# A change to a kernel

A Trainium2 kernel in raw Bass. Each change is traced through the code before it is run; then its result is given, and at the end why.

## The inputs

From the reference program:

~~~python
D_MODEL = 1024
BATCH = 1
SEQ = 512
DEPTH = 2
HEAD_DIM = 64
QBLOCK = 128
N_A = 8
N_B = 8
N_B_KV = 2
WINDOW = 128
N_C = 8
N_IDX = 8
D_IDX = 32
TOPK_MAX = 256
N_D = 8
Q_LORA = 256
KV_LORA = 128
QK_NOPE = 64
QK_ROPE = 32
V_DIM = 64
ROPE_THETA = 10000.0
REL_BUCKETS = 32
REL_MAX_EXACT = 16
REL_MAX_DIST = 128
REL_SLOTS = N_B + N_C
D_FF = 4 * D_MODEL
EPS = 1e-6
EVEN_SIZES = (N_A * HEAD_DIM, N_A * HEAD_DIM, N_A * HEAD_DIM, N_A,
              N_B * HEAD_DIM, N_B_KV * HEAD_DIM, N_B_KV * HEAD_DIM)
EVEN_IN = sum(EVEN_SIZES)
EVEN_OUT = N_A * HEAD_DIM + N_B * HEAD_DIM
ODD_SIZES = (N_C * HEAD_DIM, HEAD_DIM, HEAD_DIM,
             N_IDX * D_IDX, D_IDX, N_IDX,
             Q_LORA, KV_LORA, QK_ROPE)
ODD_IN = sum(ODD_SIZES)
ODD_OUT = N_C * HEAD_DIM + N_D * V_DIM
kernel_name = "hybrid_fox_swa_dsa_mla_trunk"
_drawn_inputs = setup_inputs
def setup_inputs(seed: int = 0) -> dict:
    key = jax.random.key(seed)
    ks = jax.random.split(key, 20)
    NE = (DEPTH + 1) // 2
    NO = DEPTH // 2
    f32 = jnp.float32
    def nrm(k, shape, fan_in):
        return jax.random.normal(k, shape, f32) * (fan_in ** -0.5)
    def gain(k, shape):
        return 1.0 + 0.02 * jax.random.normal(k, shape, f32)
    return {
        "x": jax.random.normal(ks[0], (BATCH, SEQ, D_MODEL), f32),
        "norm_mix_e": gain(ks[1], (NE, D_MODEL)),
        "w_in_e": nrm(ks[2], (NE, D_MODEL, EVEN_IN), D_MODEL),
        "b_forget": 2.0 + 0.5 * jax.random.normal(ks[3], (NE, N_A), f32),
        "sink_logits": 0.5 * jax.random.normal(ks[4], (NE, N_B), f32),
        "w_out_e": nrm(ks[5], (NE, EVEN_OUT, D_MODEL), EVEN_OUT),
        "norm_mix_o": gain(ks[6], (NO, D_MODEL)),
        "w_in_o": nrm(ks[7], (NO, D_MODEL, ODD_IN), D_MODEL),
        "norm_cq": gain(ks[8], (NO, Q_LORA)),
        "norm_ckv": gain(ks[9], (NO, KV_LORA)),
        "w_uq": nrm(ks[10], (NO, Q_LORA, N_D * (QK_NOPE + QK_ROPE)), Q_LORA),
        "w_ukv": nrm(ks[11], (NO, KV_LORA, N_D * (QK_NOPE + V_DIM)), KV_LORA),
        "w_out_o": nrm(ks[12], (NO, ODD_OUT, D_MODEL), ODD_OUT),
        "norm_mlp": gain(ks[13], (DEPTH, D_MODEL)),
        "w_mlp1": nrm(ks[14], (DEPTH, D_MODEL, D_FF), D_MODEL),
        "w_mlp2": nrm(ks[15], (DEPTH, D_FF, D_MODEL), D_FF),
        "rel_bias": 0.5 * jax.random.normal(ks[16], (REL_BUCKETS, REL_SLOTS), f32),
        "norm_final": gain(ks[17], (D_MODEL,)),
    }
def setup_inputs(seed=0):
    import zlib
    import numpy as np
    out = dict(_drawn_inputs(seed))
    spreads = {}
    factors = {'norm_mix_e': 4.436,
     'sink_logits': 8.0,
     'norm_mix_o': 5.97,
     'norm_cq': 8.0,
     'norm_ckv': 8.0,
     'norm_final': 2.868}
    for name, (base, spread) in spreads.items():
        noise = np.random.default_rng([zlib.crc32(name.encode()), seed]).standard_normal(out[name].shape)
        drawn = base * np.exp(spread * noise) if base else spread * noise
        out[name] = __import__('jax').numpy.asarray(drawn.astype(out[name].dtype))
    for name, factor in factors.items():
        out[name] = (out[name] * factor).astype(out[name].dtype)
    return out
~~~

## The kernel

This version passes the check below. Parts that the changes do not touch are left out, as marked.

~~~python
from contextlib import ExitStack
import numpy as np
import concourse.bass as bass
from concourse import mybir
F32 = mybir.dt.float32
F32R = mybir.dt.float32r
BF16 = mybir.dt.bfloat16
ALU = mybir.AluOpType
ACT = mybir.ActivationFunctionType
AX = mybir.AxisListType
P = 128
D = 1024
KT = D // P
S = 512
# ... lines 15 to 113 left out
PRODUCTS = ((A11, "z", True, 0, "x", (0, 0)), (S1, "v", True, 1, "x", (1, 1)), (S2, "z", False, 2, "x", (0, 1)),
# ... lines 115 to 120 left out
def trunk(nc, x, norm_mix_e, w_in_e, b_forget, sink_logits, w_out_e, norm_mix_o, w_in_o, norm_cq, norm_ckv,
          w_uq, w_ukv, w_out_o, norm_mlp, w_mlp1, w_mlp2, rel_bias, norm_final,
          c_onehot, c_fixed, c_rope, out):
    with ExitStack() as ctx:
# ... lines 125 to 128 left out
        bank = [ctx.enter_context(nc.psum_tensor(f"bank{i}", [P, 512], F32)) for i in range(8)]
# ... lines 130 to 132 left out
        ones = sb("ones", [P, P])
# ... lines 134 to 244 left out
        x_turned = sem("x_turned")
        x_copied_a = sem("x_copied_a")
        x_copied_v = sem("x_copied_v")
# ... lines 248 to 414 left out
        def pt_bank_of(j, i):
            banks = [b for _, b, _, _, _ in pt_parts(j)]
# ... lines 417 to 501 left out
        def _(sp):
# ... lines 503 to 551 left out
                    if g + 1 < FAST:
                        load_first_quarters(layer, g + 1)
                        sp.wait_ge(quarter_lo, HALVES * (G + 1))
                        load_quarter(layer, g + 1, "z", 1, 1)
                load_first(layer, n0, FAST, range(2, KT))
                if layer == 0:
                    sp.wait_ge(combo_lo, PARTS * FAST)
                    sp.wait_ge(quarters_made, 8 * FAST)
                    sp.dma_start(uq_raw, w_uq[0].rearrange("(k p) n -> p k n", p=P)).then_inc(low_loaded, 16)
                    sp.dma_start(ukv_raw, w_ukv[0]).then_inc(low_loaded, 16)
                w2 = w_mlp2[layer].rearrange("(g k p) n -> g p k n", p=P, k=KT)
                for m in range(KT):
                    n = n0 + KT * (FAST + 1) + m
                    sp.wait_ge(w_hi, n - 1)
                    sp.wait_ge(w_lo, n - 1)
                    dst = raw[:, n % 2, :].rearrange("p (k n) -> p k n", k=KT)
                    sp.dma_start(dst, w2[FAST, :, :, P * m:P * (m + 1)]).then_inc(raw_loaded[n % 2], 16)
            def load_strip(j):
                slot, h = j % 2, j % NH
                if attention(j - 2) in "BC":
                    sp.wait_ge(max_ready, banks_before(j - 1))
                rows, width = (skew_b, 2 * W) if attention(j) == "B" else (skew_c, S)
                pitch = rows.shape[2]
                src = rows[h, 0:1, P - 1:P]
                src = bass.AP(src.tensor, src.offset, [[pitch - 1, P], [1, width]])
                sp.dma_start(strip_raw[:, slot, 0:width], src).then_inc(strip_loaded[slot], 16)
            def spread_bias(i):
                h = i % NH
                rows, off, width = (skew_b, C_LEN, B_LEN) if i < NH else (skew_c, 0, C_LEN)
                row = NH * (i // NH) + h
                sp.dma_start(rows[h, :, 0:width], bias_rows[row:row + 1, off:off + width].to_broadcast([P, width]))\
                    .then_inc(bias_spread, 16)
            for a in range(NQ):
                if a == 2:
                    load_slab(0)
                sp.dma_start(x_rows[a], x[0, P * a:P * (a + 1), :]).then_inc(x_loaded[a], 16)
            for dst, src in ((rstd_k[:, P:2 * P], c_fixed[:, P + N_GATE:2 * P + N_GATE]), (table[0:BUCKETS, :], rel_bias),
                             (onehot, c_onehot), (rope[:, :], c_rope),
                             (sink_in[:, :], sink_logits.to_broadcast([P, NH]))):
                sp.dma_start(dst, src).then_inc(setup_loaded, 16)
            for r in range(0, HD, NH):
                sp.dma_start(bfor[r:r + NH, :], b_forget.rearrange("a h -> h a")).then_inc(setup_loaded, 16)
            for n in range(2, LEAD + 3):
                load_slab(n)
            sp.wait_ge(bias_copied, 1)
            sp.dma_start(bias_rows, bias_out).then_inc(bias_stored, 16)
            for s in FIRST_STEPS:
                for n in SLABS_AT.get(s, ()):
                    load_slab(n + 3)
                if s == 10:
                    load_slab(W_SPARE_B)
                if s == -1:
                    sp.wait_ge(bias_stored, 16)
                for i in SPREAD_AT.get(s, ()):
                    spread_bias(i)
                if NH <= s + 4 < 2 * NH:
                    if s + 4 == NH:
                        sp.wait_ge(bias_spread, 16 * NH)
                        sp.wait_ge(fg_in, 3)
                    load_strip(s + 4)
            load_slab(N_OUT0 + 4)
            for n in range(N_OUT0 + 5, N_MLP0):
                load_slab(n)
            sp.wait_ge(pt_ready, pt_before(2 * NH))
            load_mlp(0, N_MLP0, "mlp0")
            for n in range(N_IN1, N_OUT1 + 4):
                load_slab(n)
            sp.wait_ge(late_lo, 8)
            sp.wait_ge(bias_spread, 16 * 2 * NH)
            for j in range(3 * NH, 4 * NH):
                load_strip(j)
            for n in range(N_OUT1 + 4, N_MLP1):
                load_slab(n)
            sp.wait_ge(pt_ready, pt_before(4 * NH))
            load_mlp(1, N_MLP1, "mlp1")
            for a in range(NQ):
                sp.wait_ge(fin_v, a + 1)
                sp.wait_ge(fin_a, a + 1)
                sp.dma_start(out[0, P * a:P * (a + 1), :], otok[a]).then_inc(out_stored, 16)
            sp.wait_ge(out_stored, 16 * NQ)
# ... lines 632 to 637 stand in the diff
                return mm(dst, lhs[1], rhs[0], start=False, stop=stop, skip_group_check=not check)
            def slab(n, slot, dst, acts, tile_wait=None, width=P, norm_part=None, after=KT - 1, hooks={}):
                pe.wait_ge(w_hi, n + 1)
                pe.wait_ge(w_lo, n + 1)
                for k in range(KT):
                    if tile_wait:
                        tile_wait(k)
                    cols = slice(width * k, width * (k + 1))
                    last = product(dst, (wh[:, slot, cols], wl[:, slot, cols]), (acts[0][:, k, :], acts[1][:, k, :]),
                                   start=k == 0, stop=k == KT - 1)
                    if k == KT - 1:
                        last.then_inc(slab_done, 1)
                    if norm_part and k == after:
                        norm_part()
                    if k in hooks:
                        hooks[k]()
            def slab_tiles(n, ks, whole, act=lambda a, k: (xh, xl)[a][:, k, :]):
                pe.wait_ge(w_hi, n + 1)
                pe.wait_ge(w_lo, n + 1)
                for k in ks:
                    cols = slice(P * k, P * (k + 1))
                    w = weights(n)
                    last = product(pj(n)[:, :], (w[0][:, cols], w[1][:, cols]), (act(0, k), act(1, k)),
                                   start=k == whole[0], stop=k == whole[-1])
                if ks[-1] == whole[-1]:
                    last.then_inc(slab_done, 1)
            def sum_squares(norm):
                if norm in ("cq", "ckv"):
                    pe.wait_ge(sq_ready, SQ_BEFORE[norm] + NORM_TILES[NORMS.index(norm)])
                else:
                    pe.wait_ge(sq_added, ADD_BEFORE[norm] + NORM_TILES[NORMS.index(norm)] - 1)
                second = sq[:, 1, :] if norm == "cq" else None
                for a in range(NQ):
                    last = mm(bank[0][:, a:a + 1], sqsum[:, P * a:P * (a + 1)], ones[:, 0:1], start=True, stop=second is None)
                    if second is not None:
                        last = mm(bank[0][:, a:a + 1], second[:, P * a:P * (a + 1)], ones[:, 0:1], start=False, stop=True)
                last.then_inc(sum_ready, 1)
            def spread(norm):
                pe.wait_ge(diag_ready, NORMS.index(norm) + 1)
                mm(bank[0][:, :], ones[:, :], sq[:, 0, :], start=True, stop=True).then_inc(spread_done, 1)
            def turn_values(n, b):
                pe.wait_ge(slab_taken, n + 1)
                for a in range(NQ):
                    last = nc.tensor.transpose(bank[b][:, P * a:P * (a + 1)], tbuf[:, n % 2, P * a:P * (a + 1)],
                                               ident[:, :])
                last.then_inc(vt_ready, 1)
            def turn_output(a, half):
                for k in range(4):
                    last = nc.tensor.transpose(out_rows(a, half)[:, P * k:P * (k + 1)],
                                               xT[:, 4 * half + k, P * a:P * (a + 1)], ident[:, :])
                last.then_inc(fin_turned[half], 1)
            def first_slabs(n0, norm, g):
                for s in range(KT):
                    n = KT * g + (n0 + s)
                    pe.wait_ge(slab_taken, n - 3)
                    wait = (lambda k: pe.wait_ge(xg_lo, XG_BEFORE[norm] + k + 1)) if s == 0 else None
                    part = {0: lambda: sum_squares(norm), 1: lambda: spread(norm)}.get(s) if isinstance(g, int) and g == 0 else None
                    slab(n, (n0 + s) % 2, pj(n0 + s)[:, :], xn, wait, norm_part=part, after=6 - 2 * s)
            def fast_group(layer, n0, norm, g):
                G0 = FAST * layer
                first_slabs(n0, norm, g)
                for i, (c, pair, fresh, slot, _, _) in enumerate(PRODUCTS):
                    pe.wait_ge(quarter_lo, HALVES * g + (HALVES * G0 + 2 * i + 2))
                    if i < 3 or i == 5:
                        pe.wait_ge(combo_lo, PARTS * g + (PARTS * G0 + {0: 13, 1: 14, 2: 15, 5: 16}[i]))
                    w = quarter_w[slot]
                    for b in range(2):
                        if i >= 2:
                            pe.wait_ge(product_taken, BANKS_DONE * g + (BANKS_DONE * G0 + 2 * (i - 2) + b + 1))
                        for d in range(2):
                            dst = bank[{"z": 2, "v": 0}[pair] + b][:, HS * d:HS * (d + 1)]
                            c0 = P * (2 * b + d)
                            for j in range(4):
                                cols = slice(HD2 * (j % 2) + c0, HD2 * (j % 2) + c0 + P)
                                last = product(dst, (w[0][j // 2][:, cols], w[1][j // 2][:, cols]),
                                               (combo_h[:, c, j, :], combo_l[:, c, j, :]), start=fresh and d == j == 0,
                                               stop=j == 3, check=False)
                        last.then_inc(product_done, 1)
            def plain_group(layer, n0, norm):
                first_slabs(n0, norm, FAST)
# ... lines 718 to 727 left out
            def scores(j):
# ... lines 729 to 747 left out
                for i, (blk, b, col, width, _) in enumerate(units(j)):
# ... lines 749 to 753 left out
                    if kind == "B":
# ... lines 755 to 760 left out
                        mm(dst, qh, kb[0][:, kv, ks], start=True, stop=False)
                        last = mm(dst, qh, kb[1][:, kv, ks], start=False, stop=True)
                    else:
                        dst = bank[b][:, col:col + width]
                        if kind == "A":
                            own, e = pairs[(h // 2) % 2], h % 2
                            mm(dst, own["q"][:, e, qs], own["k1"][:, e, 0:width], start=True, stop=False)
                            mm(dst, own["q2"][:, e, qs], own["k2"][:, e, 0:width], start=False, stop=False)
                            last = mm(dst[:, P * blk:P * (blk + 1)], ident_b[:, :], causal[:, :], start=False, stop=True)
                        elif kind == "D":
                            product(dst, (qd[0][:, slot, qs], qd[1][:, slot, qs]),
                                    (kd[0][:, slot, 0:width], kd[1][:, slot, 0:width]), start=True, stop=False)
                            last = mm(dst[:, P * blk:P * (blk + 1)], ident_b[:, :], causal[:, :], start=False, stop=True)
                        else:
                            t = h // 2
                            q = (xh, xl)[h % 2][:, t, qs]
                            mm(dst, q, kc[0][:, 0:width], start=True, stop=False)
                            last = mm(dst, q, kc[1][:, 0:width], start=False, stop=not blk)
                            if blk:
                                c0, w = SC[blk]
                                last = mm(dst, ident_b[:, :], mask_c[:, c0:c0 + w], start=False, stop=True)
# ... lines 782 to 789 left out
            def turn_probs(j, parts_of=lambda kind: range(4)):
# ... lines 791 to 801 left out
                for i in parts_of(attention(j)):
# ... lines 803 to 805 left out
                    for q in range(q0, q0 + nq, P):
                        blk = q // P
                        _, _, _, width, pcol = unit_of(j, blk)
# ... lines 809 to 813 left out
                        if j >= 2 * NH:
                            done = mm(dst, probs[:, slot, c:c + P], diag[slot][:, q:q + P], start=True, stop=True)
# ... lines 816 to 819 left out
            def values_of(j, dst, stationary, check=True):
                for i, (kt, b, col, q0, nq) in enumerate(pt_parts(j)):
# ... lines 822 to 824 left out
                    mm(out_q, stationary(kt), probT_h[:, pc:pc + nq], start=i == 0, stop=False, skip_group_check=not check)
                    last = mm(out_q, stationary(kt), probT_l[:, pc:pc + nq], start=False, stop=i == 3,
# ... lines 827 to 871 left out
            def latent_keys(t):
                if t == 0:
                    pe.wait_ge(norm_ready, NORMS.index("ckv") + 1)
                else:
                    pe.wait_ge(dq_taken, 2 * t + 1)
                product(key_bank(t)[:, :], (wuk[0][:, P * t:P * (t + 1)], wuk[1][:, P * t:P * (t + 1)]),
                        ckv).then_inc(dk_ready, 1)
            def heads(first, last, steps):
                for s in steps:
                    if first <= s + 2 < last:
                        scores(s + 2)
                    if latent(first, s + 4):
                        latent_query((s + 4) % NH)
                    if first <= s:
                        values(s)
                    if first <= s + 1 < last:
                        turn_probs(s + 1)
                    if latent(first, s + 4) and s % 2 == 0:
                        latent_keys((s + 4) % NH // 2)
            def first_slab(n, norm_part=None, after=KT - 1):
                if n >= 4:
                    pe.wait_ge(slab_taken, n - 1 if n >= 6 else n - 3)
                if n >= 6 and is_v(n - 2):
                    pe.wait_ge(p_lo, placed(n - 2))
                rows = HD if n == FA else P
                slab(n, n % 2, pj(n)[0:rows, :], (xh, xl), (lambda k: pe.wait_ge(xg_lo, k + 1)) if n == 0 else None,
                     width=rows, norm_part=norm_part, after=after)
            def turn_own(n):
                pe.wait_ge(slab_taken, n + 1)
                for a in range(NQ):
                    last = nc.tensor.transpose(pj(n)[:, P * a:P * (a + 1)], tbuf[:, n % 2, P * a:P * (a + 1)], ident[:, :])
                last.then_inc(vt_ready, 1)
            def first_out_tiles(i, k0, k1):
                if i < 2:
                    pe.wait_ge(slab_taken, N_OUT0 - 1 + i)
                else:
                    pe.wait_ge(exp_done, banks_before(NH if i == 2 else 2 * NH))
                if k1 < KT:
                    pe.wait_ge(att_lo, k1)
                else:
                    pe.wait_ge(att_last_lo, 1)
                slab_tiles(N_OUT0 + i, range(k0, k1), range(KT), att)
            def first_parts(kind):
                return range(3 if kind == "A" else 4)
            def last_part(kind):
                return [3]
            def first_step(s):
                if s + 2 < 2 * NH:
                    scores(s + 2)
                if 0 <= s < NH:
                    turn_probs(s, last_part)
                ns = slabs_of(s)
                for n in slabs_of(s - 1):
                    if is_v(n) and n not in V_INSIDE:
                        turn_own(n)
                for n in ns:
                    if n - 1 in V_INSIDE:
                        first_slab(n, lambda: turn_own(n - 1), 2)
                    else:
                        first_slab(n)
                for part in OUT_TILES_AT.get(s, ()):
                    first_out_tiles(*part)
                if 0 <= s:
                    first_values(s)
                if s == 2 * NH - 1:
                    for part in LAST_OUT_TILES:
                        first_out_tiles(*part)
                if 0 <= s + 1 < 2 * NH:
                    turn_probs(s + 1, first_parts)
            def out_projection(n0, last):
                order = OUT_ORDER1
                pe.wait_ge(o_pair_lo, NH - 1)
                slab_tiles(n0, order[:-1], order)
                values(last - 1)
                slab_tiles(n0 + 1, order[:-1], order)
                pe.wait_ge(o_pair_lo, NH)
                slab_tiles(n0, order[-1:], order)
                slab_tiles(n0 + 1, order[-1:], order)
                for n in range(n0 + 2, n0 + KT):
                    if n >= n0 + 4:
# ... lines 952 to 957 stand in the diff
                for half in range(2):
                    for k in range(4):
                        last = nc.tensor.transpose(bank[2 * a + half][:, P * k:P * (k + 1)],
                                                   x_tok[a][half][:, P * k:P * (k + 1)], ident[:, :])
                    last.then_inc(x_turned, 1)
                if a == 2:
                    pe.wait_ge(gains_loaded, 16 * 7)
                    pe.wait_ge(x_copied_v, 1)
                    nc.tensor.transpose(bank[0][:, 0:N_GAIN], g_rows, ident[0:N_GAIN, 0:N_GAIN]).then_inc(gains_turned, 1)
            def bias_products():
                pe.wait_ge(setup_loaded, 16 * N_SETUP)
                for c in range(2):
# ... lines 970 to 975 stand in the diff
            first_slab(3)
            bias_products()
            first_slab(4, lambda: turn_own(3), 4)
            for s in FIRST_STEPS:
                first_step(s)
            for i in range(3):
                first_out_tiles(i, KT - 1, KT)
            first_out_tiles(3, 3, KT)
            for n in range(N_OUT0 + 4, N_OUT0 + KT):
                pe.wait_ge(slab_taken, n - 3)
                if n == N_OUT0 + 7:
                    pe.wait_ge(o_sum, 2 * NH)
                slab_tiles(n, range(KT), range(KT), att)
            mlp(0, N_MLP0, "mlp0")
            def input_slab(i, hooks={}):
                n = N_IN1 + i
                pe.wait_ge(slab_taken, n - 1 if i == 6 else n - 3)
                slab(n, n % 2, pj(n)[:, :], (xh, xl), (lambda k: pe.wait_ge(xg_lo, 2 * KT + k + 1)) if i == 0 else None,
                     hooks=hooks)
            input_slab(0, {6: lambda: sum_squares("mix_o")})
            input_slab(1, {4: lambda: spread("mix_o")})
            input_slab(2)
            pe.wait_ge(slab_taken, N_IN1 + 2)
            slab_tiles(N_IN1 + 3, range(2), range(KT))
            pe.wait_ge(wi_scaled, 1)
            for a in range(NQ):
                last = nc.tensor.transpose(bank[7][:, 8 * a:8 * a + 8], w_scaled[:, P * a:P * (a + 1)],
                                           ident[0:8, 0:8])
            last.then_inc(wi_turned, 1)
            for n, (g, blk) in enumerate(IDX_GROUPS):
                if n == 0:
                    pe.wait_ge(ki_lo, 1)
                    pe.wait_ge(ki_spread, 1)
                if n == 1:
                    pe.wait_ge(widx_ready, 1)
                    pe.wait_ge(idx_added, 2)
                if n >= 2:
                    pe.wait_ge(idx_added, 4 * n - 2)
                if blk == 1:
                    pe.wait_ge(qi_lo, g + 1)
                w = SC[blk][1]
                qs = slice(P * blk, P * (blk + 1))
                for a, b in ((0, 0), (0, 1), (1, 0)):
                    for i in range(4):
                        rows = slice(32 * i, 32 * (i + 1))
                        last = mm(idx_bank(4 * n + i)[:, 0:w], qi[a][rows, g, qs], ki[b][rows, 0:w], start=(a, b) == (0, 0), stop=a == 1)
                        if a == 1:
                            last.then_inc(idx_ready, 1)
                for m, k in IDX_TILES[n]:
                    if k == 0:
                        pe.wait_ge(slab_taken, N_IN1 + m - 1)
                    slab_tiles(N_IN1 + m, [k], range(KT))
            slab_tiles(N_IN1 + 5, range(2, KT), range(KT))
            def latent_values(a):
                if a == 0:
                    pe.wait_ge(p_lo, SPLIT0 + 3)
                    pe.wait_ge(low_lo, N_LOW)
                if a >= 2:
                    pe.wait_ge(dv_lo, a - 1)
                ts = slice(P * a, P * (a + 1))
                product(bank[1 + a % 2][:, :], (ckv[0][:, ts], ckv[1][:, ts]), wuv).then_inc(dv_ready, 1)
            pe.wait_ge(idx_added, 4 * len(IDX_GROUPS))
            def cq_read():
                pe.wait_ge(norm_ready, NORMS.index("cq") + 1)
                sum_squares("ckv")
            def first_latents():
                heads(2 * NH, 4 * NH, steps1[:1])
            input_slab(6, {2: lambda: sum_squares("cq")})
            input_slab(7, {1: lambda: spread("cq"), 6: cq_read})
            pe.wait_ge(widx_ready, 1)
            turn_values(N_IN1 + 6, 3)
            input_slab(8, {4: lambda: spread("ckv"), 7: first_latents})
            latent_values(0)
            latent_values(1)
            input_slab(9, {4: lambda: heads(2 * NH, 4 * NH, steps1[1:2])})
            latent_values(2)
            latent_values(3)
            input_slab(10, {1: lambda: heads(2 * NH, 4 * NH, steps1[2:3])})
            heads(2 * NH, 4 * NH, steps1[3:-1])
            out_projection(N_OUT1, 32)
# ... lines 1056 to 1068 left out
        def _(act):
# ... lines 1070 to 1177 left out
            def quarter_rounded(G, i, halves=range(2)):
                _, _, _, slot, name, _ = PRODUCTS[i]
# ... lines 1180 to 1254 left out
            def load_exp():
                nc.scalar.activation(spare[:, :], ones[:, 0:1], ACT.Exp)
# ... lines 1257 to 1386 left out
            nc.scalar.activation(spare[:, :], ones[:, 0:1], ACT.Sqrt)
# ... lines 1388 to 1397 left out
            for m in range(KT):
                if m in (0, 4):
                    act.wait_ge(x_copied_v, 2 * NQ - 1 + m // 4)
# ... lines 1401 to 1414 left out
            nc.scalar.activation(spare[:, :], ones[:, 0:1], ACT.Ln)
# ... lines 1416 to 1501 left out
        def _(pool):
# ... lines 1503 to 1547 left out
            def pair_lo(s):
                tile, _ = out_tile(s)
# ... lines 1550 to 1581 left out
            def output_lo(j):
                tile, _ = out_tile(j)
# ... lines 1584 to 1648 left out
        def _(dve):
# ... lines 1650 to 1777 left out
            def quarter_low(G, i, half):
                _, _, _, slot, name, _ = PRODUCTS[i]
# ... lines 1780 to 1791 left out
            def product_added(G, i):
                _, pair, _, _, _, (tokens, cols) = PRODUCTS[i]
# ... lines 1794 to 1804 left out
            def fast_group(layer, n0, g):
# ... lines 1806 to 1811 left out
                for s in range(KT):
# ... lines 1813 to 1847 left out
                    else:
                        dve.wait_ge(sums_made, SUMS * G + 4 * j + 4)
                        for k, (c0, c1, src, _) in enumerate(second_combos(j)):
# ... lines 1851 to 1914 left out
            def maxima(j):
# ... lines 1916 to 1923 left out
                for i, (blk, b, col, w, _) in enumerate(us):
# ... lines 1925 to 1944 left out
            def normalise(j):
                sums(j)
                dve.wait_ge(rsum_ready, j + 1)
                for blk, _, _, w, pc in units(j):
# ... lines 1949 to 1957 left out
            def outputs_summed(s):
                _, r = out_tile(s)
# ... lines 1960 to 1962 left out
            def last_output_lo():
                j = 2 * NH - 1
                tile, _ = out_tile(j)
# ... lines 1966 to 2043 left out
            v.memset(ones[:, :], 1.0).then_inc(memsets_done, 1)
            for half, a in ((0, 0), (1, 0), (0, 1), (1, 1), (0, 2), (1, 2), (0, 3), (1, 3)):
                dve.wait_ge(x_turned, 2 * a + half + 1)
                v.tensor_copy(xT[:, 4 * half:4 * half + 4, P * a:P * (a + 1)],
                              bank[2 * a + half][:, :].rearrange("p (k c) -> p k c", k=4)).then_inc(x_copied_v, 1)
            dve.wait_ge(x_copied_v, 2 * NQ)
# ... lines 2050 to 2166 left out
~~~

## The check

Each version is built for the chip and then run in the instruction-level simulator with its race detector on. The run must end, and the outputs must be finite and agree with the reference within bounds. A version can fail by a data race, a semaphore race, a deadlock, NaN or inf, wrong values, a read of memory that it has not written, or a refusal by the build. The simulator fills memory that was never written with NaN and refuses most reads of bytes that still belong to an earlier tile.

## Change 1, to the kernel above

~~~diff
--- before.py
+++ after.py
@@ -632,6 +632,9 @@
         @block.tensor
         def _(pe):
             mm = nc.tensor.matmul
+            def keep_busy(b, count):
+                for _ in range(count):
+                    mm(bank[b][:, 0:P], ones[:, :], ones[:, :], start=True, stop=True)
             def product(dst, lhs, rhs, start=True, stop=True, check=True):
                 mm(dst, lhs[0], rhs[0], start=start, stop=False, skip_group_check=not check)
                 mm(dst, lhs[0], rhs[1], start=False, stop=False, skip_group_check=not check)
@@ -952,6 +955,8 @@
                         pe.wait_ge(slab_taken, n - 3)
                     slab_tiles(n, order, order)
             steps1 = head_steps(2 * NH, 4 * NH)
+            pe.wait_ge(memsets_done, 1)
+            keep_busy(7, 14)
             pe.wait_ge(fixed_loaded, 16)
             for a in range(NQ):
                 pe.wait_ge(x_loaded[a], 16)
@@ -970,6 +975,7 @@
                     last = mm(bank[1 + c][0:2 * NH, :], table, onehot[:, 512 * c:512 * (c + 1)], start=True, stop=True)
                 last.then_inc(bias_made, 1)
             pe.wait_ge(memsets_done, 1)
+            keep_busy(4, 16)
             first_slab(0)
             first_slab(1, lambda: spread("mix_e"), 0)
             first_slab(2)
~~~

### Trace

1. The hunks.
- Hunk 1 defines `keep_busy(b, count)`: `count` matmuls on TensorE. Each reads SBUF `ones[:, :]` as both operands and writes `bank[b][:, 0:P]` with `start=True, stop=True`. It adds no increment.
- Hunk 2 adds `pe.wait_ge(memsets_done, 1)` and `keep_busy(7, 14)` at the head of the TensorE stream, before the input transposes. It touches `ones`, `bank[7]` columns 0 to 127 and `memsets_done`.
- Hunk 3 adds `keep_busy(4, 16)` after the existing `pe.wait_ge(memsets_done, 1)` and before `first_slab(0)`. It touches `ones` and `bank[4]` columns 0 to 127.

2. Legality. `ones` is `[P, P]` in SBUF. The output is 128 partitions by 128 fp32 columns, inside one 2 KiB bank. No memory is allocated. The dtype given by `sb` is left out; both operands are the same tensor, so the two dtypes match.

3. Is `ones` written before the first new read? VectorE runs `v.memset(ones[:, :], 1.0).then_inc(memsets_done, 1)`, and hunk 2 waits for `memsets_done` >= 1. The increment sits on the memset itself. Other increments of `memsets_done`, if any, are in lines left out. On the one printed increment, the wait covers the write.

4. Can the earlier wait deadlock? The memset precedes VectorE's waits on `x_turned`. What VectorE runs before the memset is left out. In the printed lines no cycle forms.

5. `bank[7]` in hunk 2. The 14 matmuls come first. The loop then writes `bank[2 * a + half]`: a=0 gives banks 0 and 1, a=2 gives banks 4 and 5, a=3 gives banks 6 and 7. The transposes for a=3, half=1 overwrite all four 128-column blocks of `bank[7]`. The Trainium skill, "PSUM — Partial Sum Buffer", states that matmuls start and complete in program order, so the filler lands before the transposes. VectorE reads `bank[7]` only after `dve.wait_ge(x_turned, 8)`, which the last transpose raises. No other engine can be in `bank[7]` earlier according to the printed lines.

6. `bank[4]` in hunk 3: who last used it? TensorE writes it at a=2, half=0. The increments run a=0: 1, 2; a=1: 3, 4; a=2: 5, 6; a=3: 7, 8. So `x_turned` reaches 5 after `bank[4]`.
VectorE copies in the order (half, a) = (0,0), (1,0), (0,1), (1,1), (0,2), (1,2), (0,3), (1,3), reading banks 0 to 7 in turn. The fifth copy waits on `x_turned` >= 2*2+0+1 = 5, reads all 512 columns of `bank[4]` into `xT[:, 0:4, 256:384]`, and raises `x_copied_v` to 5.

7. Does TensorE wait for `x_copied_v` >= 5 before the new writes into `bank[4]`? The waits between the transposes and `keep_busy(4, 16)`:
- `pe.wait_ge(gains_loaded, 16 * 7)`, a DMA count.
- `pe.wait_ge(x_copied_v, 1)` at a == 2, which covers the copy out of `bank[0]` only.
- `pe.wait_ge(x_loaded[a], 16)` for a=3, a DMA count.
- `pe.wait_ge(memsets_done, 1)`, already met in hunk 2.
The kernel text marks lines 970 to 975 as standing in the diff. Those six lines are the `mm` into `bank[1 + c]`, `last.then_inc(bias_made, 1)`, the `memsets_done` wait and the first three `first_slab` calls, so nothing is hidden there. `bias_products` is only defined at that point; it is called after `first_slab(3)`. None of these waits reaches `x_copied_v` >= 5.

8. What ordered the old code? The first matmul of `first_slab(0)` goes through `tile_wait`, `pe.wait_ge(xg_lo, k + 1)`, together with `w_hi` and `w_lo`. The producer of `xg_lo` is left out. VectorE's `dve.wait_ge(x_copied_v, 2 * NQ)` follows the copies. In any case those waits stand inside `slab`, after the 16 filler matmuls, so they cannot order them.

9. The consequence. TensorE writes `bank[4][:, 0:128]` on all 128 partitions while VectorE's fifth copy may be pending or in flight on the same bytes. The read and the write have no ordering edge on any schedule. The same PSUM page states that two engines on one bank and quadrant at once raise a collision error, and that colliding reads return wrong data. If the filler lands first, `xT[:, 0, 256:384]` receives 128.0 in place of the transposed input. TensorE has only eight transposes left after a=2 while VectorE copies a whole bank at a time, so the overlap is plausible in time too.

10. Remaining places. Later groups into `bank[4]` or `bank[7]` follow on TensorE in program order. The printed groups open with `start=True`, apart from `fast_group`, whose reuse concerns banks 0 to 3 and its own earlier products. The filler's written-bits therefore change no sum. Semaphore counts are unchanged, since `keep_busy` increments nothing.

11. Weighing. Hunks 1 and 2 close: the memset wait covers `ones`, and program order plus `x_turned` >= 8 covers `bank[7]`. Hunk 3 leaves a missing edge between the fifth `tensor_copy` and the first matmul of `keep_busy(4, 16)`. The race detector should flag it near the start of the run, before any wrong value reaches the output comparison. The forecast is a data race on `bank[4]`.

Verdict before the run: it fails with a data race (chance of passing: 5 in 100).

### Result

The version failed with a data race.

~~~text
PsumBankConflict: PSUM bank conflict (core 0): PE WRITE(bank4) and the earlier DVE READ(bank4) both use PSUM bank 4, partitions 0-31, and nothing orders them: the earlier instruction is DVE instruction #7 and engine PE is only synchronized with DVE instructions through #3.
Prior Instruction I-9535 : DVE TensorCopy wait:S[x_turned]>=5 out=[dt.float32@xT_set+256:[[4096, 128], [512, 4], [1, 128]]] in=[dt.float32@bank4_set:[[512, 128], [1, 512]]]  update:S[x_copied_v]++1
Current Instruction I-647 :  PE Matmult wait:S[memsets_done]>=1 out=[dt.float32@bank4_set:[[512, 128], [1, 128]]] in=[dt.float32@ones_set:[[128, 128], [1, 128]], dt.float32@ones_set:[[128, 128], [1, 128]]] start_tensor_calc=True stop_tensor_calc=True tile_size=(128, 128) tile_position=(0, 0) 
~~~

## Trying a fix

Steps 6 and 7 of the trace found this. The DVE TensorCopy I-9535, instruction #7, waits for `x_turned` >= 5 and reads bank 4. The PE Matmult I-647 is the first of `keep_busy(4, 16)`, and PE is synchronized with DVE only through #3. It needs `x_copied_v` >= 5.

~~~diff
--- before.py
+++ after.py
@@ -976,4 +976,5 @@
                 last.then_inc(bias_made, 1)
             pe.wait_ge(memsets_done, 1)
+            pe.wait_ge(x_copied_v, 5)
             keep_busy(4, 16)
             first_slab(0)
~~~

The fifth `tensor_copy` raises `x_copied_v` to 5 when it completes, so the filler follows the last printed read of bank 4. That copy needs only `x_turned` >= 5, which TensorE raises before this wait, so no cycle forms. The sixth to eighth increments follow the counted ones on VectorE. The remaining risk is a left-out reader of bank 4, for instance on ScalarE through `x_copied_a`; it is likely absent, since VectorE copies all eight banks. Chance of passing: 88 in 100.

The patched version passed the check.

The run confirms that ordering the filler after the fifth copy is enough for the check; the patched version was not run on a chip. The patch cures the fault with the one count that bank 4 needs. It keeps all of the change and gives up the overlap of the 16 fillers with the second to fifth copies; the wait on `x_copied_v` >= 1 at a == 2 already put them after the first. That ScalarE reads nothing there was a guess at left-out lines, marked as likely; the run reported no such conflict.

## Why change 1 failed

The rule comes from the Trainium skill, "PSUM — Partial Sum Buffer": two engines must not use one bank and quadrant at once, so the bank needs a semaphore guard. Before the change, TensorE's next write after the input transposes and the gains transpose came inside `first_slab(0)`, behind its waits on `w_hi`, `w_lo` and `xg_lo`. That `xg_lo` follows the copies is likely, but its producer is left out.

A chip could be harmed too, depending on timing: by that page an overlap raises the collision error and can corrupt the read, and a filler landing first would replace transposed input in `xT` (not run).

The trace in hindsight. Steps 6 and 7 decided it, and both hold.

Steps 2, 3, 4 and 8 rested on left-out lines: the dtype of `ones`, other increments of `memsets_done`, VectorE's earlier work and the producer of `xg_lo`. The message shows `ones` as float32. The patched version keeps hunks 1 and 2, which settles the doubts of steps 3 and 4 for the simulator.

To carry over. When filler matmuls are added into a PSUM bank, find the last earlier access to that bank, read or write, by each other engine and the semaphore count its completion raises. Then check that TensorE waits for that count, or for a later event ordered after it, before the first filler, because waits inside the following call come too late.
